# A change to a kernel

A Trainium2 kernel in raw Bass. Each change is traced through the code before it is run; then its result is given, and at the end why.

## The inputs

From the reference program:

~~~python
D_MODEL = 1024
BATCH = 1
SEQ = 256
DEPTH = 1
GRID_W = 64
CTX_LEN = 256
D_MIX = D_MODEL
D_FOURIER = D_MIX // 4
FOURIER_GROUPS = 4
D_FG = D_FOURIER // FOURIER_GROUPS
HEAD_DIM = 64
NA_HEADS = (D_MIX // 2) // HEAD_DIM
D_NA = NA_HEADS * HEAD_DIM
D_CONV = D_MIX - D_FOURIER - D_NA
CONV_WIDTH = 3
D_IN_PROJ = D_FOURIER + 3 * D_NA + 3 * D_CONV
NA_KH = 8
NA_KW = 16
NA_QB = 16
NA_KB = 32
N_GROUPS = 4
EXPERTS_PER_GROUP = 8
N_EXPERTS = N_GROUPS * EXPERTS_PER_GROUP
TOP_K = 2
D_EXPERT = 512
EPS = 1e-6
NEG_INF = -1e30
DEPTH_2 = 4
N_HEADS = D_MODEL // HEAD_DIM
SWA_KV_HEADS = max(1, N_HEADS // 8)
N_MIXERS = 3
SB_BLOCK = 128
MOBA_BLOCK = 256
MOBA_TOPK = 3
MOBA_QCHUNK = 16
SWA_WINDOW = 128
ROPE_THETA = 10000.0
D_FF = -(-8 * D_MODEL // (3 * 256)) * 256
_drawn_inputs = setup_inputs
def setup_inputs(seed=0):
    out = dict(first_inputs(seed))
    for name, value in second_inputs(seed + 1).items():
        if name != "x":
            out[name + "_2"] = value
    return out
def setup_inputs(seed=0):
    import zlib
    import numpy as np
    out = dict(_drawn_inputs(seed))
    spreads = {}
    factors = {'norm2': 2.68,
     'rpb': 8.0,
     'b_rg': 8.0,
     'b_re': 5.396,
     'norm_gain_2': 4.065,
     'moba_qk_gain_2': 8.0,
     'swa_qk_gain_2': 8.0,
     'swa_sinks_2': 200.0}
    for name, (base, spread) in spreads.items():
        noise = np.random.default_rng([zlib.crc32(name.encode()), seed]).standard_normal(out[name].shape)
        drawn = base * np.exp(spread * noise) if base else spread * noise
        out[name] = __import__('jax').numpy.asarray(drawn.astype(out[name].dtype))
    for name, factor in factors.items():
        out[name] = (out[name] * factor).astype(out[name].dtype)
    return out
~~~

## The kernel

This version passes the check below. Parts that the changes do not touch are left out, as marked.

~~~python
from contextlib import ExitStack
import numpy as np
import concourse.bass as bass
from concourse import mybir
F32 = mybir.dt.float32
ALU = mybir.AluOpType
ACT = mybir.ActivationFunctionType
AX = mybir.AxisListType
P = 128
D = 1024
KT = D // P
T = 256
TT = T // P
HD = 64
SCALE = HD ** -0.5
EPS = 1e-6
NEG = -1e30
GRID_W, NA_KW, NA_KH = 64, 16, 8
NA_HEADS = 8
NA_PAIRS = NA_HEADS // 2
PAIRS = D // (2 * HD)
G, EG = 4, 8
E = G * EG
FE = 512
FT_E = FE // P
DFF = 2816
FT = DFF // P
GU = FT // 2
MODS = 6 * KT
RING = 3
SLOT = 4096
TRI = 3 * P
LAYERS = 4
R_EXP1, R_EXP2 = 8, 25
KINDS = ("sb", "moba", "swa", "sb")
CONST = {}
_at = 0
for _name, _n in (("ident", P), ("ones", P), ("headones", P), ("rot", P), ("suffix", P), ("cos", T), ("sin", T),
                  ("mask_sb", TRI), ("mask_moba", TRI), ("mask_swa", TRI), ("mask_na", T),
                  ("dft", TT * 2 * T), ("cd", P), ("sd", P), ("iota", E), ("eps", 1), ("zero", 1)):
    CONST[_name] = (_at, _at + _n)
    _at += _n
N_CONST = _at
VEC = {}
# ... lines 45 to 50 left out
N_VEC = _at
N_HEAD = 4
PHASES = (
# ... lines 54 to 57 left out
FIRST = {}
_at = 0
for _name, _n, _ in PHASES:
    FIRST[_name] = _at
    _at += _n
def build(nc, ins, out, subs=2 + 2 * LAYERS):
    layers = [i for i in range(LAYERS) if 2 + 2 * i < subs]
    phases = PHASES[:[4, 5][min(subs, 2) - 1]] + PHASES[5:5 + 2 * max(0, subs - 2)]
    ctx = ExitStack()
    with ctx:
        def sb(name, shape):
            return ctx.enter_context(nc.sbuf_tensor(name, shape, F32))
        def sem(name):
            return ctx.enter_context(nc.semaphore(name))
        const = sb("const_sb", [P, N_CONST])
# ... lines 73 to 77 left out
        xsq = sb("xsq", [P, KT, T])
        xn = sb("xn", [P, KT, T])
        hT = sb("hT", [P, KT, T])
        rinv = sb("rinv", [P, T])
        mixT = sb("mixT", [P, KT, T])
        work = sb("work", [P, 3, 4 * 2 * T])
        gact = [sb(f"gact{s}", [P, 2, T]) for s in range(RING)]
# ... lines 85 to 89 left out
        qk = sb("qk", [P, 2 * T])
        qn = sb("qn", [P, 2 * T])
        qr = sb("qr", [P, 2 * T])
# ... lines 93 to 97 left out
        small = sb("small", [P, 16, TT])
        comb = sb("comb", [P, TT, E])
        combT = sb("combT", [E, T])
        comb_e = sb("comb_e", [E, T])
        bank = [ctx.enter_context(nc.psum_tensor(f"bank{i}", [P, 512], F32)) for i in range(8)]
        soft = work[:, 0, :].rearrange("p (c n) -> p c n", c=4)
        prob = work[:, 1, :].rearrange("p (c n) -> p c n", c=4)
        probT = work[:, 2, :].rearrange("p (h n) -> p h n", h=2)
        hid = work[:, :, :].rearrange("p a b -> p (a b)")[:, 0:FT * T].rearrange("p (f t) -> p f t", f=FT)
        rt = work[:, 0, 0:12 * TT * E].rearrange("p (i t e) -> p i t e", i=12, t=TT)
        lnms = xn[:, KT - 1, :]
        hcT = ada_sum[:, 0:KT * T].rearrange("p (k t) -> p k t", k=KT)
        ctxT = ada_sum[:, KT * T:2 * KT * T].rearrange("p (k t) -> p k t", k=KT)
        b16 = ada_ring[0][:, :].rearrange("p (c n) -> p c n", n=T)
        bias = b16.rearrange("p (q h) n -> p q h n", q=TT)
        def cst(name, lo=0, n=None):
            a, b = CONST[name]
            return const[:, a + lo:(a + lo + n) if n else b]
        def vc(name, lo=0, n=None):
            a, b = VEC[name]
            return vec[:, a + lo:(a + lo + n) if n else b]
        landed = [sem(f"landed{s}") for s in range(RING)]
        used = [sem(f"used{s}") for s in range(RING)]
# ... lines 121 to 136 left out
            "qk_proj", "raw", "ssum", "ln", "rinv", "qn_ready", "rope", "rot", "qr_ready", "v_ready", "scores",
            "s_ready", "mx", "m_ready", "sink_in", "sink_e", "e_ready", "den", "rs", "p_ready", "t_done", "pt_act", "pt_dve",
            "o_done", "o_ready")}
        route_done, route_act, route_step, comb_done, comb_ready = (
            sem(n) for n in ("route_done", "route_act", "route_step", "comb_done", "comb_ready"))
        comb_sel, comb_bc, moe_gu, moe_silu, moe_mul, moe_hid = (
            sem(n) for n in ("comb_sel", "comb_bc", "moe_gu", "moe_silu", "moe_mul", "moe_hid"))
        zeroed = sem("zeroed")
        ffn_silu, ffn_hid = sem("ffn_silu"), sem("ffn_hid")
        stored = sem("stored")
        block = ctx.enter_context(nc.Block())
        def slot(n):
            return ring[n % RING]
        def wait_chunk(eng, n, r=0):
            eng.wait_ge(landed[n % RING], 16 * (n // RING + 1) + 16 * r)
        def wait_used(eng, n, r=0):
            eng.wait_ge(used[n % RING], n // RING + 1 + r)
        def steps(eng, lo, hi, body):
            rounds = (hi - lo) // RING
            if rounds >= 2:
                with eng.Fori(0, rounds) as r:
                    for s in range(RING):
                        body(lo + s, r)
            else:
                rounds = 0
            for step in range(lo + RING * rounds, hi):
                body(step, 0)
        def norm_bank(e):
            return bank[4 if e == 2 or e > 4 and e % 2 else 3]
        def epoch(layer):
            kind = KINDS[layer] == "sb"
            return PAIRS * sum((KINDS[i] == "sb") == kind for i in range(layer))
        @block.sync
        def _(sp):
            sp.dma_start(vec[:, :], ins["vec"]).then_inc(loaded, 16)
            sp.dma_start(const[:, :], ins["const"]).then_inc(loaded, 16)
            sp.dma_start(ctxT, ins["ctxT"]).then_inc(x_loaded, 16)
            sp.dma_start(xT[:, :, :], ins["xT"]).then_inc(x_loaded, 16)
            for name, count, width in phases:
                n0 = FIRST[name]
                def load(step, r):
                    if n0 + step >= RING:
                        wait_used(sp, n0 + step - RING, r)
                    sp.dma_start(slot(n0 + step)[:, 0:width], ins[name][step + RING * r]).then_inc(landed[(n0 + step) % RING], 16)
# ... lines 181 to 232 left out
        def _(pe):
            mm = nc.tensor.matmul
            def norm(e):
                b = norm_bank(e)
                for k in range(KT):
                    pe.wait_ge(sq_ready, KT * e + k + 1)
                    m = mm(b[:, 0:T], cst("ones"), xsq[:, k, :], start=k == 0, stop=k == KT - 1)
                m.then_inc(ssq_done, 1)
            def project(dst, w, lo, h):
                for k in range(KT):
                    m = mm(dst, w[:, k, lo:lo + P], h[:, k, :], start=k == 0, stop=k == KT - 1)
                return m
            def rows(dst, w, lo, n, h):
                for t in range(TT):
                    for k in range(KT):
                        m = mm(dst[:, t, :], h[:, k, t * P:(t + 1) * P], w[:, k, lo:lo + n], start=k == 0, stop=k == KT - 1)
                return m
            def chunk3(n, cols):
                return slot(n)[:, 0:KT * cols].rearrange("p (k n) -> p k n", k=KT)
            def out_proj(name):
                for c in range(2):
                    n = FIRST[name] + c
                    wait_chunk(pe, n)
                    w = chunk3(n, 512)
                    for f in range(4):
                        project(bank[(4 + 4 * c + f) % 8][:, 0:T], w, f * P, mixT).then_inc(y_done if f < 3 else used[n % RING], 1)
            def values(o, h, tiles, cols):
                for i, kt in enumerate(tiles):
                    (a, b), (c, d) = cols(kt)
                    m = mm(o[64 * h:64 * h + 64, a:b], vv[:, kt, 64 * h:64 * h + 64], probT[:, h, c:d],
                           start=i == 0, stop=i == len(tiles) - 1, skip_group_check=True)
                return m
            def tri(kt):
                return ((0, T), (0, T)) if kt == 0 else ((P, T), (T, TRI))
# ... lines 267 to 269 left out
            def ada(n, dst, r=0):
                wait_chunk(pe, n, r)
                w = chunk3(n, 512)
                for f in range(4):
                    for k in range(KT):
                        m = mm(dst[:, 2 * f:2 * f + 2], w[:, k, f * P:(f + 1) * P], cc[:, k, :], start=k == 0, stop=k == KT - 1)
                return m
# ... lines 277 to 316 left out
            def na_pair(j, first, last):
# ... lines 318 to 336 left out
                            m = nc.tensor.transpose(bank[4 + c][:, kt * P:(kt + 1) * P], prob[:, c, kt * P:(kt + 1) * P], cst("ident"))
                    m.then_inc(na["t_done"], 1)
                if not last:
                    pe.wait_ge(na["qk_ready"], j + 1)
                    ada(n0 + 1, bank[2][:, 0:8], r).then_inc(used[(n0 + 1) % RING], 1)
                    ada(n0 + 2, bank[2][:, 8:16], r).then_inc(used[(n0 + 2) % RING], 1)
                if not first:
                    pe.wait_ge(na["pt_act"], j)
# ... lines 345 to 364 left out
            if subs > 1:
                norm(2)
                pe.wait_ge(h_ready, KT * 3)
                rows(bank[0][:, 0:TT * (G + E)].rearrange("p (t n) -> p t n", t=TT), wr, 0, G + E, hT).then_inc(route_done, 1)
                pe.wait_ge(comb_done, 1)
                for t in range(TT):
                    m = nc.tensor.transpose(bank[1][0:E, t * P:(t + 1) * P], comb[:, t, :], cst("ident"))
                m.then_inc(route_done, 1)
                pe.wait_ge(zeroed, 1)
                pe.wait_ge(comb_ready, 1)
                for b in range(4, 8):
                    mm(bank[b][:, :], cst("ones"), qr[:, :], start=True, stop=False, skip_group_check=True)
                n0 = FIRST["moe"]
                with pe.Fori(0, E) as e:
                    pe.wait_ge(comb_sel, e + 1)
                    mm(bank[3][:, 0:T], cst("ones")[0:E, :], comb_e[:, :], start=True, stop=True).then_inc(comb_bc, 1)
                    wait_chunk(pe, n0, e)
                    wait_chunk(pe, n0 + 1, e)
                    for f in range(FT_E):
                        if f == 3:
                            pe.wait_ge(moe_hid, 4 * e + 1)
                        m = project(bank[f % 3][:, 0:T], chunk3(n0, 512), f * P, hT)
                        if f == 3:
                            m.then_inc(used[n0 % RING], 1)
                        m = project(bank[f % 3][:, T:2 * T], chunk3(n0 + 1, 512), f * P, hT)
                        m.then_inc(moe_gu if f < 3 else used[(n0 + 1) % RING], 1)
                    wait_chunk(pe, n0 + 2, e)
                    w = slot(n0 + 2)[:, :].rearrange("p (k n) -> p k n", k=FT_E)
                    for k in range(FT_E):
                        pe.wait_ge(moe_hid, 4 * e + k + 1)
                        for d in range(KT):
                            m = mm(bank[4 + d // 2][:, (d % 2) * T:(d % 2 + 1) * T], w[:, k, d * P:(d + 1) * P], hid[:, k, :],
                                   start=False, stop=False, skip_group_check=True)
                    m.then_inc(used[(n0 + 2) % RING], 1)
                norm(3)
            for i in layers:
                pe.wait_ge(ada_summed, 12 * (i + 1))
                if i == 0:
# ... lines 403 to 409 left out
                base = epoch(i)
                def sb_pair(step, r, first=False, last=False):
                    j = step + RING * r + base
                    n = n0 + step
                    if not last:
                        wait_chunk(pe, n, r)
                        w = chunk3(n, 3 * P)
                        project(bank[0][:, 0:T], w, 0, hT)
                        project(bank[0][:, T:2 * T], w, P, hT).then_inc(sk["qk_proj"], 1)
                    if not first:
                        pe.wait_ge(sk["sp_ready"], j)
# ... lines 421 to 426 left out
                    if not last:
                        pe.wait_ge(sk["v_ready"], j)
                        rows(bank[1][:, 0:T].rearrange("p (t n) -> p t n", t=TT), w, 2 * P, P, hT).then_inc(used[n % RING], 1)
                    if not first:
                        pe.wait_ge(sk["v_ready"], j)
# ... lines 432 to 458 left out
                                m = nc.tensor.transpose(bank[6 + h][:, c * P:(c + 1) * P], prob[:, h, c * P:(c + 1) * P], cst("ident"))
# ... lines 460 to 488 left out
                def gate_up(step, r):
                    n = n0 + step
                    s = step % RING
                    wait_chunk(pe, n, r)
                    if step >= RING:
                        pe.wait_ge(ffn_hid, GU * i + step - (RING - 1) + RING * r)
                    w = chunk3(n, 512)
                    for half in range(2):
                        for f in range(2):
                            m = project(bank[2 * s + half][:, f * T:(f + 1) * T], w, half * 2 * P + f * P, hT)
                    m.then_inc(used[n % RING], 1)
# ... lines 500 to 504 left out
                def down(step, r):
                    n = n1 + step
                    wait_chunk(pe, n, r)
                    if step >= RING - 1:
                        pe.wait_ge(x_done, KT * (3 + 2 * i) + step - (RING - 1) + RING * r)
                    w = slot(n)[:, 0:FT * P].rearrange("p (k n) -> p k n", k=FT)
                    b = bank[5 + step % RING]
                    for k in range(FT):
                        m = mm(b[:, 0:T], w[:, k, :], hid[:, k, :], start=k == 0, stop=k == FT - 1)
                    m.then_inc(used[n % RING], 1)
# ... lines 515 to 518 left out
        def _(act):
            A = nc.scalar.activation
            def copy(o, i):
                return nc.scalar.copy(o, i)
            def norm(e, src, ready, out_t, g, shift):
                for k in range(KT):
                    if ready:
                        act.wait_ge(ready[0], ready[1] + (k + 1) * ready[2])
                    A(xsq[:, k, :], src[:, k, :], ACT.Square).then_inc(sq_ready, 1)
                act.wait_ge(ssq_done, e + 1)
                A(lnms, norm_bank(e)[:, 0:T], ACT.Ln, scale=1.0 / D, bias=cst("eps")).then_inc(ln_ms, 1)
                act.wait_ge(ln_ms, e + 1)
                A(rinv[:, :], lnms, ACT.Exp, scale=-0.5).then_inc(rinv_ready, 1)
                for k in range(KT):
                    act.wait_ge(xn_ready, KT * e + k + 1)
                    A(out_t[:, k, :], xn[:, k, :], ACT.Identity, scale=g(k), bias=shift(k)).then_inc(h_ready, 1)
# ... lines 535 to 538 left out
            def gcol(i):
                return lambda k: gain[:, i, k:k + 1]
            def scol(t, lo):
                return lambda k: t[:, lo + k:lo + k + 1]
# ... lines 543 to 547 left out
            act.wait_ge(mix_proj, 2)
            copy(gact[0][:, :, :], bank[2][:, :].rearrange("p (t n) -> p t n", t=2)).then_inc(mix_act, 1)
            act.wait_ge(dft_pe, 1)
            copy(soft[:, 0, :], bank[4][:, :])
            copy(soft[:, 1, :], bank[5][:, :]).then_inc(dft_act, 1)
            act.wait_ge(dft_pe, 2)
            copy(prob[:, 0, 0:T], bank[6][:, 0:T])
            copy(prob[:, 1, 0:T], bank[7][:, 0:T]).then_inc(dft_act, 1)
            act.wait_ge(dft_pe, 3)
            copy(mixT[:, 0, :], bank[4][:, 0:T])
            copy(mixT[:, 1, :], bank[5][:, 0:T]).then_inc(dft_act, 1)
            def na_pair(j, first, last):
                if not first:
# ... lines 561 to 564 left out
                if not last:
                    act.wait_ge(na["qk_proj"], j + 1)
                    copy(qk[:, :], bank[0][:, :])
                    copy(qn[:, 0:T], bank[2][:, 0:T]).then_inc(na["qk_ready"], 1)
                if not first:
                    act.wait_ge(na["t_done"], j)
# ... lines 571 to 574 left out
                    act.wait_ge(na["o_done"], j)
                    copy(mixT[:, 1 + j, :], bank[3][:, 0:T]).then_inc(na["o_ready"], 1)
            na_pair(0, True, False)
            with act.Fori(1, NA_PAIRS) as j:
                na_pair(j, False, False)
            na_pair(NA_PAIRS, False, True)
            if subs > 1:
                act.wait_ge(mods_ready, 2)
                norm(2, xT, (x_done, 0, 1), hT, gcol(2), scol(mod, 3 * KT))
                act.wait_ge(route_step, R_EXP1)
                A(rt[:, 4, :, 0:G], rt[:, 0, :, 0:G], ACT.Exp).then_inc(route_act, 1)
                act.wait_ge(route_step, R_EXP2)
                A(small[:, 8, :], small[:, 7, :], ACT.Exp).then_inc(route_act, 1)
                with act.Fori(0, E) as e:
                    for f in range(FT_E):
                        if f < 3:
                            act.wait_ge(moe_gu, 3 * e + f + 1)
                        else:
                            wait_used(act, FIRST["moe"] + 1, e)
                        A(gact[f % 3][:, 0, :], bank[f % 3][:, 0:T], ACT.Silu).then_inc(moe_silu, 1)
                norm(3, xT, (x_done, KT, 1), xT, lambda k: vc("normf", k, 1), lambda k: cst("zero"))
            for i in layers:
                if i == 0:
# ... lines 598 to 602 left out
                base = epoch(i)
                def sb_pair(step, r, first=False, last=False):
                    j = step + RING * r + base
                    lne = prob[:, 0:2, 0:TRI]
# ... lines 607 to 613 left out
                    if not last:
                        act.wait_ge(sk["qk_proj"], j + 1)
                        copy(qk[:, :], bank[0][:, :]).then_inc(sk["qk_ready"], 1)
                    if not first:
                        act.wait_ge(sk["w_ready"], j)
                        A(probT[:, :, 0:TRI], prob[:, 2:4, 0:TRI], ACT.Exp).then_inc(sk["a_ready"], 1)
                        act.wait_ge(sk["o_done"], j)
                        copy(mixT[:, j - 1 - base, :], bank[3][:, 0:T]).then_inc(sk["o_ready"], 1)
                def sf_pair(step, r, first=False, last=False):
                    j = step + RING * r + base
                    if not first:
# ... lines 625 to 656 left out
                def silu(step, r):
                    s = step % RING
                    wait_used(act, n0 + step, r)
                    A(gact[s][:, :, :], bank[2 * s][:, :].rearrange("p (t n) -> p t n", t=2), ACT.Silu).then_inc(ffn_silu, 1)
# ... lines 661 to 664 left out
        def _(dve):
            V = nc.vector
            count = {}
            def then(ins, s):
                count[s] = count.get(s, 0) + 1
                ins.then_inc(CH[s], 1)
                dve.wait_ge(CH[s], count[s])
            CH = {"mods": mods_step, "route": route_step}
            def normalise(e):
                dve.wait_ge(rinv_ready, e + 1)
                for k in range(KT):
                    V.tensor_tensor(xn[:, k, :], (ctxT if e == 0 else xT)[:, k, :], rinv[:, :], ALU.mult).then_inc(xn_ready, 1)
            def update(c, f, n, a, g):
                if f < 3:
                    dve.wait_ge(y_done, 6 * a + 3 * c + f + 1)
                else:
                    wait_used(dve, n)
                d = 4 * c + f
                V.scalar_tensor_tensor(xT[:, d, :], bank[(4 + d) % 8][:, 0:T], mod[:, g * KT + d:g * KT + d + 1], xT[:, d, :],
                                       ALU.mult, ALU.add).then_inc(x_done, 1)
# ... lines 685 to 705 left out
            def row_softmax_in(k, j):
                dve.wait_ge(k["mx"], j)
                V.tensor_scalar(stat[:, 1, :], stat[:, 0, :], -1.0, None, ALU.mult).then_inc(k["m_ready"], 1)
            def na_pair(j, first, last):
# ... lines 710 to 730 left out
                if not last:
                    wait_used(dve, FIRST["na"] + 2, j)
                    V.tensor_tensor(mod[:, bass.ds(2 * KT + 8 * j, 8)], bank[2][:, 0:16].rearrange("p (m c) -> p m c", c=2)[:, :, 0],
                                    vec[:, bass.ds(VEC["b_ada"][0] + 2 * KT + 8 * j, 8)], ALU.add).then_inc(na["ada_ready"], 1)
                    if not first:
                        dve.wait_ge(na["o_done"], j)
                    wait_used(dve, FIRST["na"], j)
                    V.tensor_copy(vv[:, :, :], bank[1][:, :].rearrange("p (t n) -> p t n", t=4)).then_inc(na["v_ready"], 1)
            dve.wait_ge(bias_masked, 1)
# ... lines 740 to 748 left out
            if subs > 1:
                V.memset(qr[:, :], 0.0).then_inc(zeroed, 1)
                normalise(2)
                dve.wait_ge(route_done, 1)
                R = lambda i, n=E: rt[:, i, :, 0:n]
                S = lambda i: small[:, i, :]
                B = lambda a, n: a.unsqueeze(2).broadcast_to([P, TT, n])
                iota = lambda n: cst("iota", 0, n).unsqueeze(1).broadcast_to([P, TT, n])
                then(V.tensor_tensor(logit[:, :, :], bank[0][:, 0:TT * (G + E)].rearrange("p (t n) -> p t n", t=TT),
                                     vc("b_route").unsqueeze(1).broadcast_to([P, TT, G + E]), ALU.add), "route")
                def first_max(x, mx, eq, idx, hot, n):
                    then(V.tensor_reduce(mx, x, AX.X, ALU.max), "route")
                    then(V.tensor_tensor(eq, x, B(mx, n), ALU.is_equal), "route")
                    then(V.tensor_scalar(eq, eq, -64.0, None, ALU.mult), "route")
                    then(V.tensor_tensor(eq, eq, iota(n), ALU.add), "route")
                    then(V.tensor_reduce(idx, eq, AX.X, ALU.min), "route")
                    then(V.tensor_tensor(hot, eq, B(idx, n), ALU.is_equal), "route")
                lg = logit[:, :, 0:G]
                first_max(lg, S(0), R(1, G), S(1), R(3, G), G)
                then(V.tensor_tensor(R(0, G), lg, B(S(0), G), ALU.subtract), "route")
                then(V.tensor_scalar(R(5, G), R(3, G), -NEG, NEG, ALU.mult, ALU.add), "route")
                then(V.tensor_tensor(R(6).rearrange("p t (g e) -> p t g e", g=G),
                                     logit[:, :, G:G + E].rearrange("p t (g e) -> p t g e", g=G),
                                     R(5, G).unsqueeze(3).broadcast_to([P, TT, G, EG]), ALU.add), "route")
                first_max(R(6), S(4), R(1), S(5), R(7), E)
                then(V.tensor_scalar(R(8), R(7), 2 * NEG, None, ALU.mult), "route")
                then(V.tensor_tensor(R(8), R(8), R(6), ALU.add), "route")
                first_max(R(8), S(6), R(1), S(5), R(9), E)
                then(V.tensor_tensor(S(7), S(6), S(4), ALU.subtract), "route")
                dve.wait_ge(route_act, 1)
                then(V.tensor_reduce(S(2), R(4, G), AX.X, ALU.add), "route")
                then(V.reciprocal(S(3), S(2)), "route")
                dve.wait_ge(route_act, 2)
                then(V.tensor_scalar(S(9), S(8), 1.0, None, ALU.add), "route")
                then(V.reciprocal(S(10), S(9)), "route")
                then(V.tensor_tensor(S(11), S(10), S(3), ALU.mult), "route")
                then(V.tensor_tensor(S(12), S(11), S(8), ALU.mult), "route")
                then(V.tensor_tensor(R(10), R(7), B(S(11), E), ALU.mult), "route")
                then(V.tensor_tensor(R(11), R(9), B(S(12), E), ALU.mult), "route")
                V.tensor_tensor(comb[:, :, :], R(10), R(11), ALU.add).then_inc(comb_done, 1)
                dve.wait_ge(route_done, 2)
                V.tensor_copy(combT[:, :], bank[1][0:E, 0:T]).then_inc(comb_ready, 1)
                dve.wait_ge(comb_ready, 1)
                with dve.Fori(0, E) as e:
                    V.tensor_scalar(comb_e[:, :], combT[:, :], const[0:E, bass.ds(CONST["ident"][0] + e, 1)], None,
                                    ALU.mult).then_inc(comb_sel, 1)
                    for f in range(FT_E):
                        dve.wait_ge(moe_silu, 4 * e + f + 1)
                        V.tensor_tensor(gact[f % 3][:, 1, :], gact[f % 3][:, 0, :], bank[f % 3][:, T:2 * T], ALU.mult).then_inc(moe_mul, 1)
                        dve.wait_ge(moe_mul, 4 * e + f + 1)
                        if f == 0:
                            dve.wait_ge(comb_bc, e + 1)
                            wait_used(dve, FIRST["moe"] + 2 - RING, e)
                        V.tensor_tensor(hid[:, f, :], gact[f % 3][:, 1, :], bank[3][:, 0:T], ALU.mult).then_inc(moe_hid, 1)
                wait_used(dve, FIRST["moe"] + 3 * E - 1)
                for d in range(KT):
                    V.scalar_tensor_tensor(xT[:, d, :], bank[4 + d // 2][:, (d % 2) * T:(d % 2 + 1) * T],
                                           mod[:, 5 * KT + d:5 * KT + d + 1], xT[:, d, :], ALU.mult, ALU.add).then_inc(x_done, 1)
                normalise(3)
            for i in layers:
# ... lines 809 to 817 left out
                def values(k, step, r, j, first):
                    if not first:
                        dve.wait_ge(k["o_done"], j)
                    wait_used(dve, n0 + step, r)
                    V.tensor_copy(vv[:, 0:2, :], bank[1][:, 0:T].rearrange("p (t n) -> p t n", t=TT)).then_inc(k["v_ready"], 1)
                def sb_pair(step, r, first=False, last=False):
                    j = step + RING * r + base
                    mask = cst("mask_sb")
                    if not first:
# ... lines 827 to 831 left out
                        V.scalar_tensor_tensor(soft[:, 2:4, 0:TRI], soft[:, 0:2, 0:TRI], 0.0, prob[:, 0:2, 0:TRI],
                                               ALU.max, ALU.add).then_inc(sk["sp_ready"], 1)
                        dve.wait_ge(sk["suffix"], j)
                        for h in range(2):
                            m = V.tensor_tensor(prob[:, 2 + h, 0:TRI], soft[:, h, 0:TRI], bank[6 + h][:, 0:TRI], ALU.subtract)
                        m.then_inc(sk["w_ready"], 1)
                    if not last:
                        values(sk, step, r, j, first)
                def sf_pair(step, r, first=False, last=False):
                    j = step + RING * r + base
                    kind = KINDS[i]
# ... lines 843 to 896 left out
                def gate_up(step, r):
                    s = step % RING
                    dve.wait_ge(ffn_silu, GU * i + step + 1 + RING * r)
                    V.tensor_tensor(hid[:, bass.ds(2 * step + 2 * RING * r, 2), :], gact[s][:, :, :],
                                    bank[2 * s + 1][:, :].rearrange("p (t n) -> p t n", t=2), ALU.mult).then_inc(ffn_hid, 1)
# ... lines 902 to 904 left out
                def down(step, r):
                    wait_used(dve, FIRST[f"down_{i}"] + step, r)
                    d = step + RING * r
                    x = xT[:, bass.ds(d, 1), :]
                    V.scalar_tensor_tensor(x, bank[5 + step % RING][:, 0:T].unsqueeze(1), mod[:, bass.ds(5 * KT + d, 1)], x,
                                           ALU.mult, ALU.add).then_inc(x_done, 1)
# ... lines 911 to 913 left out
def constants():
    i, t = np.arange(P), np.arange(T)
    col = {}
# ... lines 917 to 919 left out
    half, d = HD // 2, i % HD
# ... lines 921 to 932 left out
    sb = [k < q, k + P < q[:, P:]]
# ... lines 934 to 941 left out
    dft = np.stack([np.cos(w), np.sin(w)], 1).reshape(TT, P, 2, T)
# ... lines 943 to 945 left out
    norm = 1.0 / np.sqrt(T * HD)
    col["cd"] = np.where(same, np.cos(w) * norm, 0.0)
    col["sd"] = np.where(same, -np.sin(w) * norm, 0.0)
    col["iota"] = np.broadcast_to(np.arange(E), (P, E))
    col["eps"] = np.full((P, 1), EPS)
    col["zero"] = np.zeros((P, 1))
    out = np.zeros((P, N_CONST), np.float32)
# ... lines 953 to 955 left out
def cols(v):
    v = np.asarray(v)
    return np.ascontiguousarray(np.moveaxis(v.reshape(*v.shape[:-1], -1, P), -1, 0)).reshape(P, -1)
def by_row(w, lo, n):
    return w[:, lo:lo + n].reshape(-1, P, n).transpose(1, 0, 2)
def lay_out(a):
# ... lines 962 to 965 left out
    o["vec"] = np.concatenate([
# ... lines 967 to 970 left out
        np.tile(f["moba_qk_gain_2"][0].T, (2, 1)), np.tile(f["swa_qk_gain_2"][0].T, (2, 1)),
# ... lines 972 to 1018 left out
def kernel(**inputs):
    import concourse.bacc as bacc
    from concourse.bass_utils import run_bass_kernel_spmd
    nc = bacc.Bacc("TRN2", target_bir_lowering=False, num_devices=1)
    arrays = {f"in_{k}": v for k, v in lay_out(inputs).items()}
    ins = {k: nc.dram_tensor("in_" + k, arrays["in_" + k].shape, F32, kind="ExternalInput").ap() for k in
           [n[3:] for n in arrays]}
    out = nc.dram_tensor("out_xT", (P, KT, T), F32, kind="ExternalOutput").ap()
    build(nc, ins, out)
    r = run_bass_kernel_spmd(nc, [arrays], core_ids=[0])
    y = np.asarray(r.results[0]["out_xT"])
    return np.ascontiguousarray(y.transpose(2, 1, 0)).reshape(1, T, D)
~~~

## The check

Each version is built for the chip and then run in the instruction-level simulator with its race detector on. The run must end, and the outputs must be finite and agree with the reference within bounds. A version can fail by a data race, a semaphore race, a deadlock, NaN or inf, wrong values, a read of memory that it has not written, or a refusal by the build. The simulator fills memory that was never written with NaN and refuses most reads of bytes that still belong to an earlier tile. The race detector takes semaphore waits and drains, with what follows from them, as order. Queue order serves between TensorE's matmuls and transposes, except in the row-tile case below; on another engine it does not order a compute instruction's write after an earlier compute instruction's read, whatever the distance. It also counts as data races, when nothing orders them, two engines on one PSUM bank and 32-partition quadrant, reads included; two matmuls from different row tiles of one tiling mode into one bank and quadrant; and two Pool instructions in which different Q7 cores both read or both write the same 16 partitions, the cores being counted from each operand's start partition. A wait on an engine's compute instruction covers its earlier compute instructions. Most reads of SBUF or PSUM bytes last written under another tensor's name are refused, padding included.

## Change 1, to the kernel above

~~~diff
--- before.py
+++ after.py
@@ -31,13 +31,13 @@
 SLOT = 4096
 TRI = 3 * P
 LAYERS = 4
-R_EXP1, R_EXP2 = 8, 25
+WIN = 96
 KINDS = ("sb", "moba", "swa", "sb")
 CONST = {}
 _at = 0
 for _name, _n in (("ident", P), ("ones", P), ("headones", P), ("rot", P), ("suffix", P), ("cos", T), ("sin", T),
                   ("mask_sb", TRI), ("mask_moba", TRI), ("mask_swa", TRI), ("mask_na", T),
-                  ("dft", TT * 2 * T), ("cd", P), ("sd", P), ("iota", E), ("eps", 1), ("zero", 1)):
+                  ("dft", TT * 2 * T), ("cd", P), ("sd", P), ("iota", T), ("before", P), ("eps", 1), ("zero", 1)):
     CONST[_name] = (_at, _at + _n)
     _at += _n
 N_CONST = _at
@@ -99,6 +99,8 @@
         comb = sb("comb", [P, TT, E])
         combT = sb("combT", [E, T])
         comb_e = sb("comb_e", [E, T])
+        gcount = sb("gcount", [P, 3, G])
+        win = ctx.enter_context(nc.sbuf_tensor("win", [P, G + 1], mybir.dt.int32))
         bank = [ctx.enter_context(nc.psum_tensor(f"bank{i}", [P, 512], F32)) for i in range(8)]
         soft = work[:, 0, :].rearrange("p (c n) -> p c n", c=4)
         prob = work[:, 1, :].rearrange("p (c n) -> p c n", c=4)
@@ -106,6 +108,13 @@
         hid = work[:, :, :].rearrange("p a b -> p (a b)")[:, 0:FT * T].rearrange("p (f t) -> p f t", f=FT)
         rt = work[:, 0, 0:12 * TT * E].rearrange("p (i t e) -> p i t e", i=12, t=TT)
         lnms = xn[:, KT - 1, :]
+        hS = mixT
+        htok = xn[:, :, :].rearrange("p k t -> p (k t)").rearrange("p (t d) -> p t d", t=TT)
+        hW = [xn[:, :, :].rearrange("p k t -> p (k t)")[:, b * KT * WIN:(b + 1) * KT * WIN].rearrange("p (k n) -> p k n", k=KT)
+              for b in range(2)]
+        ysum = xsq
+        place = qk[:, :].rearrange("p (t n) -> p t n", t=TT)
+        placeT = qn[:, :].rearrange("p (t n) -> p t n", t=TT)
         hcT = ada_sum[:, 0:KT * T].rearrange("p (k t) -> p k t", k=KT)
         ctxT = ada_sum[:, KT * T:2 * KT * T].rearrange("p (k t) -> p k t", k=KT)
         b16 = ada_ring[0][:, :].rearrange("p (c n) -> p c n", n=T)
@@ -137,11 +146,12 @@
             "qk_proj", "raw", "ssum", "ln", "rinv", "qn_ready", "rope", "rot", "qr_ready", "v_ready", "scores",
             "s_ready", "mx", "m_ready", "sink_in", "sink_e", "e_ready", "den", "rs", "p_ready", "t_done", "pt_act", "pt_dve",
             "o_done", "o_ready")}
-        route_done, route_act, route_step, comb_done, comb_ready = (
-            sem(n) for n in ("route_done", "route_act", "route_step", "comb_done", "comb_ready"))
+        route_done, route_act, route_step, hot_ready, top_ready, win_ready, place_ready, comb_ready = (
+            sem(n) for n in ("route_done", "route_act", "route_step", "hot_ready", "top_ready", "win_ready", "place_ready", "comb_ready"))
+        perm_pe, perm_act, perm_dve, unperm = (sem(n) for n in ("perm_pe", "perm_act", "perm_dve", "unperm"))
         comb_sel, comb_bc, moe_gu, moe_silu, moe_mul, moe_hid = (
             sem(n) for n in ("comb_sel", "comb_bc", "moe_gu", "moe_silu", "moe_mul", "moe_hid"))
-        zeroed = sem("zeroed")
+        zeroed, win_in, win_out, win_zero = sem("zeroed"), sem("win_in"), sem("win_out"), sem("win_zero")
         ffn_silu, ffn_hid = sem("ffn_silu"), sem("ffn_hid")
         stored = sem("stored")
         block = ctx.enter_context(nc.Block())
@@ -161,6 +171,27 @@
                 rounds = 0
             for step in range(lo + RING * rounds, hi):
                 body(step, 0)
+        def pair_of(b):
+            return b[:, :].rearrange("p (t n) -> p t n", t=2)
+        def moe_branches(eng, expert, window=None, gather=None, scatter=None, collect=None):
+            eng.wait_ge(win_ready, 1)
+            fits = eng.value_load(win[0:1, G:G + 1], min_val=0, max_val=1)
+            with eng.If(fits == 1):
+                for g in range(G):
+                    at = window(g) if window else 0
+                    if gather:
+                        gather(g, at)
+                    with eng.Fori(0, EG) as i:
+                        expert(EG * g + i, g, at, WIN)
+                    if scatter:
+                        scatter(g, at)
+            with eng.Else():
+                if collect:
+                    collect(False)
+                with eng.Fori(0, E) as e:
+                    expert(e, None, 0, T)
+                if collect:
+                    collect(True)
         def norm_bank(e):
             return bank[4 if e == 2 or e > 4 and e % 2 else 3]
         def epoch(layer):
@@ -366,36 +397,85 @@
                 norm(2)
                 pe.wait_ge(h_ready, KT * 3)
                 rows(bank[0][:, 0:TT * (G + E)].rearrange("p (t n) -> p t n", t=TT), wr, 0, G + E, hT).then_inc(route_done, 1)
-                pe.wait_ge(comb_done, 1)
                 for t in range(TT):
-                    m = nc.tensor.transpose(bank[1][0:E, t * P:(t + 1) * P], comb[:, t, :], cst("ident"))
-                m.then_inc(route_done, 1)
+                    for k in range(KT):
+                        m = nc.tensor.transpose(bank[4 + 2 * t + k // 4][:, k % 4 * P:(k % 4 + 1) * P], hT[:, k, t * P:(t + 1) * P], cst("ident"))
+                m.then_inc(perm_pe, 1)
+                pe.wait_ge(hot_ready, 1)
+                hot = [rt[:, 3, t, 0:G] for t in range(TT)]
+                mm(bank[1][:, 0:G], cst("before"), hot[0], start=True, stop=True)
+                mm(bank[1][:, G:2 * G], cst("before"), hot[1], start=True, stop=False)
+                mm(bank[1][:, G:2 * G], cst("ones"), hot[0], start=False, stop=True)
+                mm(bank[1][:, 2 * G:3 * G], cst("ones"), hot[0], start=True, stop=False)
+                mm(bank[1][:, 2 * G:3 * G], cst("ones"), hot[1], start=False, stop=True).then_inc(perm_pe, 1)
+                pe.wait_ge(place_ready, 1)
+                for t in range(TT):
+                    mm(bank[0][0:E, 0:T], comb[:, t, :], place[:, t, :], start=t == 0, stop=t == TT - 1)
+                for t in range(TT):
+                    for q in range(TT):
+                        m = nc.tensor.transpose(bank[1][:, q * T + t * P:q * T + (t + 1) * P], place[:, t, q * P:(q + 1) * P], cst("ident"))
+                m.then_inc(perm_pe, 1)
+                pe.wait_ge(perm_act, 1)
+                for k in range(KT):
+                    for t in range(TT):
+                        m = mm(bank[4 + k // 2][:, k % 2 * T:(k % 2 + 1) * T], htok[:, t, k * P:(k + 1) * P], place[:, t, :],
+                               start=t == 0, stop=t == TT - 1)
+                m.then_inc(perm_pe, 1)
                 pe.wait_ge(zeroed, 1)
-                pe.wait_ge(comb_ready, 1)
-                for b in range(4, 8):
-                    mm(bank[b][:, :], cst("ones"), qr[:, :], start=True, stop=False, skip_group_check=True)
+                pe.wait_ge(perm_act, 3)
+                pe.wait_ge(perm_dve, 1)
                 n0 = FIRST["moe"]
-                with pe.Fori(0, E) as e:
+                def zero(banks, n):
+                    for b in banks:
+                        mm(bank[b][:, 0:n], cst("ones"), qr[:, 0:n], start=True, stop=False, skip_group_check=True)
+                def gather(g, at):
+                    pe.wait_ge(win_in, g + 1)
+                    if g >= 2:
+                        pe.wait_ge(win_out, g - 1)
+                    zero((4 + g % 2 * 2, 5 + g % 2 * 2), 4 * WIN)
+                def expert(e, g, at, n):
+                    x = hS if g is None else hW[g % 2]
                     pe.wait_ge(comb_sel, e + 1)
-                    mm(bank[3][:, 0:T], cst("ones")[0:E, :], comb_e[:, :], start=True, stop=True).then_inc(comb_bc, 1)
+                    mm(bank[3][:, 0:n], cst("ones")[0:E, :], comb_e[:, 0:n], start=True, stop=True).then_inc(comb_bc, 1)
                     wait_chunk(pe, n0, e)
                     wait_chunk(pe, n0 + 1, e)
                     for f in range(FT_E):
                         if f == 3:
                             pe.wait_ge(moe_hid, 4 * e + 1)
-                        m = project(bank[f % 3][:, 0:T], chunk3(n0, 512), f * P, hT)
-                        if f == 3:
-                            m.then_inc(used[n0 % RING], 1)
-                        m = project(bank[f % 3][:, T:2 * T], chunk3(n0 + 1, 512), f * P, hT)
-                        m.then_inc(moe_gu if f < 3 else used[(n0 + 1) % RING], 1)
+                        for half in range(2):
+                            w = chunk3(n0 + half, 512)
+                            for k in range(KT):
+                                m = mm(bank[f % 3][:, half * T:half * T + n], w[:, k, f * P:(f + 1) * P], x[:, k, 0:n],
+                                       start=k == 0, stop=k == KT - 1)
+                            if f == 3:
+                                m.then_inc(used[(n0 + half) % RING], 1)
+                            elif half == 1:
+                                m.then_inc(moe_gu, 1)
                     wait_chunk(pe, n0 + 2, e)
                     w = slot(n0 + 2)[:, :].rearrange("p (k n) -> p k n", k=FT_E)
                     for k in range(FT_E):
                         pe.wait_ge(moe_hid, 4 * e + k + 1)
                         for d in range(KT):
-                            m = mm(bank[4 + d // 2][:, (d % 2) * T:(d % 2 + 1) * T], w[:, k, d * P:(d + 1) * P], hid[:, k, :],
-                                   start=False, stop=False, skip_group_check=True)
+                            if g is None:
+                                dst = bank[4 + d // 2][:, d % 2 * T:(d % 2 + 1) * T]
+                            else:
+                                dst = bank[4 + g % 2 * 2 + d // 4][:, d % 4 * WIN:(d % 4 + 1) * WIN]
+                            m = mm(dst, w[:, k, d * P:(d + 1) * P], hid[:, k, 0:n], start=False, stop=False, skip_group_check=True)
                     m.then_inc(used[(n0 + 2) % RING], 1)
+                moe_branches(pe, expert, gather=gather, collect=lambda end: None if end else zero(range(4, 8), 512))
+                pe.wait_ge(perm_dve, 2)
+                for q in range(TT):
+                    for d in range(KT):
+                        m = nc.tensor.transpose(bank[2 * q + d // 4][:, d % 4 * P:(d % 4 + 1) * P], ysum[:, d, q * P:(q + 1) * P], cst("ident"))
+                m.then_inc(perm_pe, 1)
+                pe.wait_ge(perm_act, 4)
+                pe.wait_ge(perm_dve, 3)
+                for d in range(KT):
+                    for q in range(TT):
+                        m = mm(bank[4 + d // 2][:, d % 2 * T:(d % 2 + 1) * T], htok[:, q, d * P:(d + 1) * P], placeT[:, q, :],
+                               start=q == 0, stop=q == TT - 1)
+                    if d % 2:
+                        m.then_inc(unperm, 1)
                 norm(3)
             for i in layers:
                 pe.wait_ge(ada_summed, 12 * (i + 1))
@@ -581,17 +661,32 @@
             if subs > 1:
                 act.wait_ge(mods_ready, 2)
                 norm(2, xT, (x_done, 0, 1), hT, gcol(2), scol(mod, 3 * KT))
-                act.wait_ge(route_step, R_EXP1)
+                act.wait_ge(hot_ready, 1)
                 A(rt[:, 4, :, 0:G], rt[:, 0, :, 0:G], ACT.Exp).then_inc(route_act, 1)
-                act.wait_ge(route_step, R_EXP2)
+                act.wait_ge(top_ready, 1)
                 A(small[:, 8, :], small[:, 7, :], ACT.Exp).then_inc(route_act, 1)
-                with act.Fori(0, E) as e:
+                act.wait_ge(perm_pe, 1)
+                for b in range(4):
+                    m = copy(htok[:, b // 2, b % 2 * 512:(b % 2 + 1) * 512], bank[4 + b][:, :])
+                m.then_inc(perm_act, 1)
+                act.wait_ge(perm_pe, 3)
+                copy(placeT, bank[1][:, :].rearrange("p (q t) -> p q t", q=TT)).then_inc(perm_act, 1)
+                act.wait_ge(perm_pe, 4)
+                for b in range(2):
+                    m = copy(hS[:, 2 * b:2 * b + 2, :], pair_of(bank[4 + b]))
+                m.then_inc(perm_act, 1)
+                def expert(e, g, at, n):
                     for f in range(FT_E):
                         if f < 3:
                             act.wait_ge(moe_gu, 3 * e + f + 1)
                         else:
                             wait_used(act, FIRST["moe"] + 1, e)
-                        A(gact[f % 3][:, 0, :], bank[f % 3][:, 0:T], ACT.Silu).then_inc(moe_silu, 1)
+                        A(gact[f % 3][:, 0, 0:n], bank[f % 3][:, 0:n], ACT.Silu).then_inc(moe_silu, 1)
+                moe_branches(act, expert)
+                act.wait_ge(perm_pe, 5)
+                for b in range(2):
+                    m = copy(htok[:, b // 2, b % 2 * 512:(b % 2 + 1) * 512], bank[b][:, :])
+                m.then_inc(perm_act, 1)
                 norm(3, xT, (x_done, KT, 1), xT, lambda k: vc("normf", k, 1), lambda k: cst("zero"))
             for i in layers:
                 if i == 0:
@@ -765,7 +860,7 @@
                     then(V.tensor_tensor(hot, eq, B(idx, n), ALU.is_equal), "route")
                 lg = logit[:, :, 0:G]
                 first_max(lg, S(0), R(1, G), S(1), R(3, G), G)
-                then(V.tensor_tensor(R(0, G), lg, B(S(0), G), ALU.subtract), "route")
+                V.tensor_tensor(R(0, G), lg, B(S(0), G), ALU.subtract).then_inc(hot_ready, 1)
                 then(V.tensor_scalar(R(5, G), R(3, G), -NEG, NEG, ALU.mult, ALU.add), "route")
                 then(V.tensor_tensor(R(6).rearrange("p t (g e) -> p t g e", g=G),
                                      logit[:, :, G:G + E].rearrange("p t (g e) -> p t g e", g=G),
@@ -774,7 +869,7 @@
                 then(V.tensor_scalar(R(8), R(7), 2 * NEG, None, ALU.mult), "route")
                 then(V.tensor_tensor(R(8), R(8), R(6), ALU.add), "route")
                 first_max(R(8), S(6), R(1), S(5), R(9), E)
-                then(V.tensor_tensor(S(7), S(6), S(4), ALU.subtract), "route")
+                V.tensor_tensor(S(7), S(6), S(4), ALU.subtract).then_inc(top_ready, 1)
                 dve.wait_ge(route_act, 1)
                 then(V.tensor_reduce(S(2), R(4, G), AX.X, ALU.add), "route")
                 then(V.reciprocal(S(3), S(2)), "route")
@@ -785,23 +880,72 @@
                 then(V.tensor_tensor(S(12), S(11), S(8), ALU.mult), "route")
                 then(V.tensor_tensor(R(10), R(7), B(S(11), E), ALU.mult), "route")
                 then(V.tensor_tensor(R(11), R(9), B(S(12), E), ALU.mult), "route")
-                V.tensor_tensor(comb[:, :, :], R(10), R(11), ALU.add).then_inc(comb_done, 1)
-                dve.wait_ge(route_done, 2)
-                V.tensor_copy(combT[:, :], bank[1][0:E, 0:T]).then_inc(comb_ready, 1)
+                then(V.tensor_tensor(comb[:, :, :], R(10), R(11), ALU.add), "route")
+                dve.wait_ge(perm_pe, 2)
+                then(V.tensor_copy(gcount[:, 0, :], bank[1][:, 2 * G:3 * G]), "route")
+                then(V.memset(gcount[:, 1, :], 0.0), "route")
+                for g in range(1, G):
+                    then(V.tensor_tensor(gcount[:, 1, g:g + 1], gcount[:, 1, g - 1:g], gcount[:, 0, g - 1:g], ALU.add), "route")
+                then(V.tensor_reduce(gcount[:, 2, 0:1], gcount[:, 0, :], AX.X, ALU.max), "route")
+                then(V.tensor_scalar(win[:, 0:G], gcount[:, 1, :], float(T - WIN), None, ALU.min), "route")
+                V.tensor_scalar(win[:, G:G + 1], gcount[:, 2, 0:1], float(WIN), None, ALU.is_le).then_inc(win_ready, 1)
+                for t in range(TT):
+                    then(V.tensor_tensor(rt[:, 4, t, 0:G], bank[1][:, t * G:(t + 1) * G], gcount[:, 1, :], ALU.add), "route")
+                then(V.tensor_tensor(R(4, G), R(4, G), R(3, G), ALU.mult), "route")
+                then(V.tensor_reduce(S(13), R(4, G), AX.X, ALU.add), "route")
+                for t in range(TT):
+                    m = V.tensor_scalar(place[:, t, :], cst("iota"), small[:, 13, t:t + 1], None, ALU.is_equal)
+                m.then_inc(place_ready, 1)
+                dve.wait_ge(perm_pe, 3)
+                V.tensor_copy(combT[:, :], bank[0][0:E, 0:T]).then_inc(comb_ready, 1)
+                dve.wait_ge(perm_pe, 4)
+                for b in range(2, 4):
+                    m = V.tensor_copy(hS[:, 2 * b:2 * b + 2, :], pair_of(bank[4 + b]))
+                m.then_inc(perm_dve, 1)
                 dve.wait_ge(comb_ready, 1)
-                with dve.Fori(0, E) as e:
-                    V.tensor_scalar(comb_e[:, :], combT[:, :], const[0:E, bass.ds(CONST["ident"][0] + e, 1)], None,
+                V.memset(ysum[:, :, :], 0.0).then_inc(win_zero, 1)
+                def window(g):
+                    return dve.value_load(win[0:1, g:g + 1], min_val=0, max_val=T - WIN)
+                def gather(g, at):
+                    if g == 0:
+                        dve.wait_ge(perm_act, 3)
+                        dve.wait_ge(perm_dve, 1)
+                    V.tensor_copy(hW[g % 2], hS[:, :, bass.ds(at, WIN)]).then_inc(win_in, 1)
+                def scatter(g, at):
+                    wait_used(dve, FIRST["moe"] + 2, EG * (g + 1) - 1)
+                    if g == 0:
+                        dve.wait_ge(win_zero, 1)
+                    else:
+                        dve.wait_ge(win_out, g)
+                    for b in range(2):
+                        yb = ysum[:, 4 * b:4 * b + 4, bass.ds(at, WIN)]
+                        m = V.tensor_tensor(yb, yb, bank[4 + g % 2 * 2 + b][:, 0:4 * WIN].rearrange("p (d n) -> p d n", d=4), ALU.add)
+                    m.then_inc(win_out if g < G - 1 else perm_dve, 1)
+                def collect(end):
+                    if end:
+                        wait_used(dve, FIRST["moe"] + 3 * E - 1)
+                        for b in range(4):
+                            m = V.tensor_copy(ysum[:, 2 * b:2 * b + 2, :], pair_of(bank[4 + b]))
+                        m.then_inc(perm_dve, 1)
+                def expert(e, g, at, n):
+                    src = combT[:, :] if g is None else combT[:, bass.ds(at, n)]
+                    V.tensor_scalar(comb_e[:, 0:n], src, const[0:E, bass.ds(CONST["ident"][0] + e, 1)], None,
                                     ALU.mult).then_inc(comb_sel, 1)
                     for f in range(FT_E):
                         dve.wait_ge(moe_silu, 4 * e + f + 1)
-                        V.tensor_tensor(gact[f % 3][:, 1, :], gact[f % 3][:, 0, :], bank[f % 3][:, T:2 * T], ALU.mult).then_inc(moe_mul, 1)
+                        V.tensor_tensor(gact[f % 3][:, 1, 0:n], gact[f % 3][:, 0, 0:n], bank[f % 3][:, T:T + n], ALU.mult).then_inc(moe_mul, 1)
                         dve.wait_ge(moe_mul, 4 * e + f + 1)
                         if f == 0:
                             dve.wait_ge(comb_bc, e + 1)
                             wait_used(dve, FIRST["moe"] + 2 - RING, e)
-                        V.tensor_tensor(hid[:, f, :], gact[f % 3][:, 1, :], bank[3][:, 0:T], ALU.mult).then_inc(moe_hid, 1)
-                wait_used(dve, FIRST["moe"] + 3 * E - 1)
+                        V.tensor_tensor(hid[:, f, 0:n], gact[f % 3][:, 1, 0:n], bank[3][:, 0:n], ALU.mult).then_inc(moe_hid, 1)
+                moe_branches(dve, expert, window, gather, scatter, collect)
+                dve.wait_ge(perm_pe, 5)
+                for b in range(2, 4):
+                    m = V.tensor_copy(htok[:, b // 2, b % 2 * 512:(b % 2 + 1) * 512], bank[b][:, :])
+                m.then_inc(perm_dve, 1)
                 for d in range(KT):
+                    dve.wait_ge(unperm, d // 2 + 1)
                     V.scalar_tensor_tensor(xT[:, d, :], bank[4 + d // 2][:, (d % 2) * T:(d % 2 + 1) * T],
                                            mod[:, 5 * KT + d:5 * KT + d + 1], xT[:, d, :], ALU.mult, ALU.add).then_inc(x_done, 1)
                 normalise(3)
@@ -946,7 +1090,8 @@
     norm = 1.0 / np.sqrt(T * HD)
     col["cd"] = np.where(same, np.cos(w) * norm, 0.0)
     col["sd"] = np.where(same, -np.sin(w) * norm, 0.0)
-    col["iota"] = np.broadcast_to(np.arange(E), (P, E))
+    col["iota"] = np.broadcast_to(np.arange(T), (P, T))
+    col["before"] = i[:, None] < i[None, :]
     col["eps"] = np.full((P, 1), EPS)
     col["zero"] = np.zeros((P, 1))
     out = np.zeros((P, N_CONST), np.float32)
~~~

### Trace

1. The hunks, in diff order.
 - `R_EXP1, R_EXP2` go and `WIN = 96` comes. `iota` widens from E to T, and a `before` constant is added.
 - New SBUF tensors `gcount` (48 B a partition) and `win` (int32, 20 B).
 - New views: `hS` on mixT, `htok` and `hW` on xn, `ysum` on xsq, `place` on qk, `placeT` on qn.
 - New semaphores hot_ready, top_ready, win_ready, place_ready, perm_pe, perm_act, perm_dve, unperm, win_in, win_out, win_zero; `comb_done` goes.
 - `moe_branches`: a runtime If/Else.
 - PE: transposes into banks 4-7, counts in bank 1, permutation, window experts, un-permutation.
 - ACT: copies perm_act 1-4 and expert widths.
 - DVE: counts, `win`, `place`, gather/scatter/collect, final update per `unperm`.
 - Host: `iota` to T, `before` = i<j.

2. Removed waits. `R_EXP1`/`R_EXP2` became `hot_ready` and `top_ready`, one increment each. The `then` count for "route" is Python-side, so fewer counted steps still agree. The first unwaited instruction writes R(0); the next reads R(3) and writes R(5), which is disjoint. After S(7), the next DVE step waits `route_act` 1. R(0) and S(7) go to ACT behind their own semaphores. `comb_done` has no printed waiter left, and `route_done` now reaches 1, its only printed wait.

3. Transposes of hT. For t=0,k=0 the bank is 4; for t=1,k=7 it is 4+2+1=7, columns 384:512. Does bank 4 still hold norm(2)'s sum? ACT reads it in Ln before any `h_ready`, and PE has waited `h_ready` 24. ACT then waits perm_pe 1 and writes htok over xn and `lnms`. ACT's own earlier xn reads precede h_ready 24, which precedes perm_pe 1, so that write-after-read is ordered through PE.

4. Counts. PE waits `hot_ready`; R(3) was waited on DVE before it. Bank 1 receives columns 0:4, 4:8 and 8:12 as three groups, each ended before the next start, so clearing has_written over the whole bank (the Trainium skill's PSUM page) harms no open group. DVE waits perm_pe 2 and reads bank 1. PE next writes bank 1 only after place_ready, which follows those reads.
 - Rank: `before[k,m]` = k<m gives earlier tokens in the tile; tile 1 adds tile 0's total. `gcount[:,1]` is an exclusive prefix sum built one column at a time, each waited through `then`.
 - R(4) is rewritten only after ACT's Exp and the S(2) reduction are complete. S(13) fits in small's 16 rows.

5. Permutation. `comb` and `place` are complete at place_ready, which covers both place writes. Bank 0 gets combT in slot order; its logits were read earlier under a `then`. Bank 1 gets place transposed, at columns q*256+t*128, matching placeT[q,t]. htok as lhsT and place as rhs fill banks 4-7 after perm_act 1, so ACT has left them.
 - ACT takes placeT from bank 1 while PE is on banks 4-7, and DVE takes combT from bank 0: no shared bank.
 - ACT copies banks 4,5 (perm_act 3) and DVE copies 6,7 (perm_dve 1). PE waits both. Does dropping PE's `comb_ready` wait expose bank 0? DVE's combT read precedes the perm_dve 1 increment, which covers it.

6. `win`. Its first four entries are min(start,160) as exact integers, and the fifth is count<=96. Each engine waits `win_ready` 1, then loads the flag; the last write carries the increment and the earlier one was waited. Window check: start 40 gives 40:136; start 200 gives 160:256; a group of at most 96 lies inside. Foreign tokens in the window have zero combT weight for that group's experts and add zero.

7. Fits branch, g=0. DVE waits perm_act 3 and perm_dve 1 and copies to hW[0], xn flat 0:768. PE's htok reads ended at perm_pe 4, waited by DVE. PE waits win_in 1 and zeroes columns 0:384 of banks 4,5, setting their bits. Down projections go to d%4*96, at most 288:384, without start, so they add.
 - e=0: DVE writes comb_e and increments comb_sel; PE writes bank 3 and increments comb_bc; DVE waits it before reading bank 3. For e=1, comb_sel 2 follows DVE's last bank-3 read, and comb_e was released by comb_bc 1.
 - f=3 into bank 0 waits moe_hid 4e+1, after ACT and DVE have read f=0. The halves lie at 0:96 and 256:352, each group closed before the next.
 - hid overlaps rt: PE's hot reads ended at perm_pe 2 and ACT's at route_act, both waited.

8. Scatter. At g=0 the wait is for used[n0+2] at trip 7, when expert 7's down is complete. win_zero is waited, then banks 4,5 are added to ysum and win_out becomes 1. g=1 uses hW[1] (768:1536 of 2048) and banks 6,7, and its scatter waits win_out 1 before touching ysum. g=2 reuses hW[0]: DVE passed scatter 0 after PE's reads. PE waits win_out g-1=1 before zeroing banks 4,5. g=3 waits win_out 2; its scatter waits 3 and raises perm_dve to 2.
 - A cycle between win_in and win_out? PE at g=1 waits win_in 2, which DVE issues after scatter 0, needing only group 0's PE work. It advances.

9. Else branch. PE zeroes banks 4-7 over 512 columns; experts use hS at width 256 with the original indices. The final wait is chunk 3E-1, then four copies to ysum and perm_dve 2. The memset of ysum precedes many DVE increments later waited, so the overwrite is ordered. Both paths leave the expert semaphores at the same totals; win_in and win_out differ, but nothing later waits on them.

10. Un-permutation. PE waits perm_dve 2 and transposes ysum into banks 0-3: d=7,q=1 gives bank 3, columns 384:512. ACT copies banks 0,1 and DVE 2,3 into htok over the spent hW. PE waits perm_act 4 and perm_dve 3, then writes banks 4-7; scatter/collect reads ended at perm_dve 2. `unperm` rises after each odd d, when that bank is finished, and DVE waits d//2+1. So DVE reads bank 4 while PE may be on 5: distinct banks.
 - norm(3) uses bank 3, released by perm_dve 3. Square rewrites xsq only after x_done, following PE's ysum reads. normalise(3) rewrites xn after rinv_ready, following PE's htok reads.

11. Legality. All matmul outputs are at most 512 columns in one bank; VectorE takes one PSUM input per instruction; operands start at partition 0. The const growth is 352 floats, 1408 B, and the full SBUF and semaphore totals cannot be formed. The builder's handling of `eng.If`/`eng.Else` is not shown; nothing printed contradicts it.
 - Left-out parts of na_pair hold earlier users of qk and qn. The out_proj/x_done chain separates the printed ones.

12. Weighing: no fault found on either branch. The riskiest new access is the reuse of banks 4,5 by group 2, closed by `pe.wait_ge(win_out, g - 1)`; next is htok over hW, closed by perm_pe 5. The forecast is a pass, with the remaining doubt on unseen totals and the control-flow builder.

Verdict before the run: it passes the check (chance of passing: 83 in 100).

### Result

The version passed the check.

## Why change 1 passed

A near version failed with a data race:

~~~text
RaceCondition: Single-core race (core 0)
READ(mixT) without proper synchronization with prior op WRITE(mixT) which is DVE instruction #173, but this READ is only synchronized with DVE instructions through #171.
Prior Instruction I-7424 : DVE TensorCopy out=[dt.float32@mixT_set+1536:[[2048, 128], [1, 512]]] in=[dt.float32@bank7_set:[[512, 128], [1, 512]]]  update:S[perm_dve]++1
Current Instruction I-7449 : DVE TensorCopy out=[dt.float32@xn_set:[[2048, 128], [1, 768]]] in=[dt.float32@mixT_set:R[DVE_tmp_7452][[2048, 128], [256, 8], [1, 96]]]  update:S[win_in]++1
~~~

From that version to this one:

~~~diff
--- before.py
+++ after.py
@@ -910,4 +910,5 @@
                     if g == 0:
                         dve.wait_ge(perm_act, 3)
+                        dve.wait_ge(perm_dve, 1)
                     V.tensor_copy(hW[g % 2], hS[:, :, bass.ds(at, WIN)]).then_inc(win_in, 1)
                 def scatter(g, at):
~~~

The easiest place to break was the first window gather on the vector queue. `V.tensor_copy(hW[g % 2], hS[:, :, bass.ds(at, WIN)])` reads all eight k rows of `hS`, which is mixT. ACT writes rows 0 to 3 and raises `perm_act` to 3; the vector engine itself writes rows 4 to 7 from banks 6 and 7 and raises `perm_dve` to 1. `dve.wait_ge(perm_act, 3)` covers only ACT's half. The engine's own half needs `dve.wait_ge(perm_dve, 1)`.

The near version lacks exactly that line. Its message names the pair: I-7424, a DVE TensorCopy from bank7 into mixT at +1536 that raises perm_dve, and I-7449, the DVE TensorCopy from mixT into xn that raises win_in. The read was synchronized with DVE instructions only through #171, while the write is #173. The intervening wait on `comb_ready` covers the combT copy, which comes before both mixT copies.

The rule is in the message and in the Trainium skill's VectorE page: queue order and the DRAIN do not make a same-engine read-after-write safe. The window load from `win` waits on `win_ready`, also earlier, so it adds no cover.

Later gathers come after this wait. In the Else branch the vector engine does not read `hS`; PE does, after its own `pe.wait_ge(perm_dve, 1)`.

On a chip. No chip run of this version is shown, and a pass in the simulator leaves that open.

The trace in hindsight. The forecast was right. Step 7 states the deciding fact, "DVE waits perm_act 3 and perm_dve 1 and copies to hW[0]", but treats it as a fact in passing; it does not say that the second wait orders the engine's own bank 6 and 7 copies. Step 12 ranks group 2's reuse of banks 4,5 as riskiest, which the near run does not bear out.

Steps 11 and 12 left open the SBUF and semaphore totals and the If/Else builder; the pass settles both for this build. Step 11's remark on qk and qn rests on left-out parts, and the pass leaves no race there under the checker. Only the branch that the test's counts select was simulated; the other is not run.

To carry over. When a change splits the filling of one buffer between two engines and one of them then reads it whole, check that the reader is ordered after its own engine's writes, by a wait or an explicit drain, as well as waiting for the other's.
